# Transformer layer with delta-rule heads, convolution, latent attention and split-precision matmuls

A Trainium2 kernel in Tile, and a series of changes to it. Each change is traced through the code, then its result is given.

Weights stream from HBM through `raw` (four slots) and are split into `hi` and `lo` (three slots each), and `mm3` multiplies each pair in three matmuls accumulated in PSUM. Every `mm3` call advances a tick, and `tick` steps at most one due generator, so the delta-rule chains of the heads are interleaved with the weight matmuls. PE keeps the order in which the code writes its instructions (`manual_schedule`), while the other engines may take ready work in another order. Each head's `work` transposes its projections, forms a gram, solves a triangular system from 16-wide blocks upward, and applies the result to two 128-token chunks. Its SBUF tiles come from the pool `hd`, with two slots per tag except three for `qkv` and `zs` and one for `junk`.

## The inputs

The reference program's inputs, by name, type and shape:

~~~text
x: float32 [1, 256, 2048]
p: float32 [1, 1, 256, 256]
g_pre: float32 [1, 2048]
w_in: float32 [1, 2048, 18464]
b_gate: float32 [1, 4096]
w_conv_qkv: float32 [1, 4, 6144]
a_log: float32 [1, 16]
dt_bias: float32 [1, 16]
g_dn_out: float32 [1, 128]
w_dw: float32 [1, 31, 2048]
b_dw: float32 [1, 2048]
ln_g: float32 [1, 2048]
ln_b: float32 [1, 2048]
w_br_a: float32 [1, 2048, 2048]
w_br_b: float32 [1, 2048, 2048]
w_out: float32 [1, 2048, 2048]
g_post: float32 [1, 2048]
w_ple_gate: float32 [1, 2048, 2048]
w_ple_proj: float32 [1, 256, 2048]
g_ple: float32 [1, 2048]
positions_2: int32 [1, 256]
pre_norm_g_2: float32 [2048]
w_in_2: float32 [2048, 15424]
q_a_norm_g_2: float32 [512]
w_q_b_2: float32 [512, 3072]
kv_a_norm_g_2: float32 [512]
w_kv_b_2: float32 [512, 4096]
conv_w_2: float32 [3, 2048]
w_o_mla_2: float32 [2048, 2048]
w_o_conv_2: float32 [2048, 2048]
w_out_2: float32 [2048, 2048]
post_norm_g_2: float32 [2048]
~~~

## The kernel

This version passes the check below. Parts that the changes do not touch are left out, as marked.

~~~python
import math
from contextlib import ExitStack
import numpy as np
import concourse.bass as bass
import concourse.tile as tile
from concourse import mybir
F32 = mybir.dt.float32
F32R = mybir.dt.float32r
I32 = mybir.dt.int32
U8 = mybir.dt.uint8
AF = mybir.ActivationFunctionType
ALU = mybir.AluOpType
AX = mybir.AxisListType
P = 128
T = 256
D = 2048
NT = 16
H = 16
EPS = 1e-6
NEG = -1e30
KW = 31
PADW = KW - 1
SCALE = 1.0 / math.sqrt(192.0)
VEC = {}
NVEC = 0
# ... lines 26 to 32 left out
MAT = {}
for _i, _n in enumerate(("ident", "perm")):
    MAT[_n] = _i * P
NMAT = 8 * P
SEG = {}
for _i, _n in enumerate(("ub", "cb0", "cb1", "cfull", "cend", "neg")):
    SEG[_n] = _i * P
LEVELS = (16, 32)
NMASK = len(LEVELS) + 1
def _mats():
    a = np.arange(P)
    r, c = a[:, None], a[None, :]
    hr, hc = r // 64, c // 64
    m = np.zeros((P, NMAT), np.float32)
    def put(name, v):
        b = MAT[name] if name in MAT else 2 * P + SEG[name]
        m[:, b:b + P] = v
    put("ident", r == c)
    put("perm", (r ^ 32) == c)
    ub = (hr == hc) & (r <= c)
    put("ub", ub)
    put("cb0", np.where(ub, -1.0, 0.0))
    put("cb1", np.where(c < 64, np.where((r > c) & (r < 64), 1.0, 0.0), np.where(ub, -1.0, 0.0)))
    put("cfull", r <= c)
    put("cend", r > c)
    put("neg", np.where(c >= r, 0.0, NEG))
    k = np.zeros((P, NMASK, P), np.float32)
    for i, s in enumerate(LEVELS):
        k[:, i] = (r // (2 * s) == c // (2 * s)) & (r % (2 * s) >= s) & (c % (2 * s) < s)
    k[:, NMASK - 1] = (r < 64) & (c >= 64)
    am = np.zeros((P, 3, P), np.float32)
    am[:, 0] = np.where(c <= r, 0.0, NEG)
    am[:, 2] = am[:, 0]
    b = np.zeros((P, P + 32), np.float32)
    b[:, 0:P] = r // 16 == c // 16
    b[:, P:P + 16] = r % 16 == c[:, :16]
    b[:, P + 16:] = 1.0 - b[:, P:P + 16]
    return b, m, k.reshape(P, NMASK * P), am.reshape(P, 3 * P)
GAP = 5
AHEAD = 1
RATES = (0.22, 0.3, 0.35)
def _order():
    seq = lambda n, *js: [(n, j) for j in js]
    o = seq("w_glu", 0) + [("w_ba", None)] + seq("w_glu", *range(1, 8)) + seq("w_head", *range(H))
    for n in ("w_ga", "w_ya", "w_gb", "w_zb", "w_yb", "w_out"):
        o += seq(n, *range(4))
    o += seq("w_pp", 0, 1) + seq("w_pg", *range(4)) + seq("w_lat", 0, 1) + [("w_kr", None)] + seq("w_zm", 0)
    for g in range(4):
        o += seq("w_qr", g // 2) if g % 2 == 0 else []
        o += seq("w_v", g) + seq("w_nope", 2 * g, 2 * g + 1)
        o += seq("w_zm", g + 1) if g < 3 else []
    o += seq("w_gm", *range(4)) + seq("w_om", *range(4)) + seq("w_cv", *range(NT))
    for n in ("w_gc", "w_oc", "w_o2"):
        o += seq(n, *range(4))
    return o
class Build:
    def __init__(self, ctx, tc, i, o):
        self.tc, self.nc, self.i, self.o = tc, tc.nc, i, o
        pool = lambda name, bufs, **kw: ctx.enter_context(tc.tile_pool(name=name, bufs=bufs, **kw))
        self.main = pool("main", 1)
        self.rawp = pool("raw", 4)
        self.hlp = pool("hl", 3)
        self.small = pool("small", 2)
        self.psd = pool("psd", 4, space=bass.MemoryType.PSUM)
        self.pss = pool("pss", 4, space=bass.MemoryType.PSUM)
        self.dram = pool("dram", 2, space=bass.MemoryType.DRAM)
        self.now = 0
        self.active, self.waiting = [], []
# ... lines 101 to 104 left out
        for n, j in _order():
            w = i[n] if j is None else i[n][j]
            if len(w.shape) == 2:
                w = w.unsqueeze(0)
            for c in range(w.shape[0]):
                wv = w[c].rearrange("p (k n) -> p k n", k=4)
                self.queue += [wv[:, 0:2], wv[:, 2:4]]
    def big(self, tag, dt=F32, w=T, name=None):
        return self.main.tile([P, NT, w], dt, tag=tag, name=name or tag)
    def vec(self, name, j=0, n=1):
        b = VEC[name] + j
        return self.vecs[:, b:b + n]
    def mat(self, name):
        return self.mats[:, MAT[name]:MAT[name] + P]
    def ps(self):
        t = self.pss.tile([P, 512], F32, tag="s", name="s")
        return t
    def consts(self):
        nc, i = self.nc, self.i
        self.vecs = self.main.tile([P, NVEC], F32, name="vecs")
        nc.scalar.dma_start(self.vecs[:, :NT], i["vecs"][:, :NT])
        nc.gpsimd.dma_start(self.vecs[:, NT:], i["vecs"][:, NT:])
        self.mats = self.main.tile([P, 2 * P], F32, name="mats")
        nc.gpsimd.dma_start(self.mats, i["mats"][:, 0:2 * P])
        self.masks = self.main.tile([P, NMASK, P], U8, name="masks")
        self.ones = self.main.tile([P, P], F32, name="ones")
        nc.vector.memset(self.ones, 1.0)
        self.mhalf = self.main.tile([P, 1], F32, name="mhalf")
        nc.vector.memset(self.mhalf, -0.5)
    def split(self, hi, lo, src):
        self.nc.scalar.copy(hi, src)
        self.nc.vector.tensor_tensor(out=lo, in0=src, in1=hi.bitcast(F32), op=ALU.subtract)
    def chain(self, gen, delay=0):
        self.waiting.append((self.now + delay, gen))
    def admit(self, force=False):
        while self.waiting and len(self.active) < self.limit and (force or self.waiting[0][0] <= self.now):
            self.active.append([self.now, self.waiting.pop(0)[1]])
    def step(self, c):
        try:
            n = next(c[1])
            c[0] = self.now + (GAP if n is None else n)
        except StopIteration:
            self.active.remove(c)
    def tick(self):
        self.now += 1
        self.admit()
        due = [c for c in self.active if c[0] <= self.now]
        if due:
            self.step(min(due, key=lambda c: c[0]))
        if self.conv_todo:
            self.conv_credit += self.conv_rate
            n = int(self.conv_credit)
            self.conv_credit -= n
            self.conv_run(n)
    def drain(self):
        self.admit(True)
        while self.active:
            self.step(min(self.active, key=lambda c: c[0]))
            self.admit(True)
    def load(self):
        w = self.queue.pop(0)
        raw = self.rawp.tile([P, 2, 512], F32, tag="raw", name="raw")
        self.nc.sync.dma_start(raw, w)
        hi = self.hlp.tile([P, 2, 512], F32R, tag="hi", name="hi")
        lo = self.hlp.tile([P, 2, 512], F32R, tag="lo", name="lo")
        if self.fine:
            for k in range(2):
                self.split(hi[:, k], lo[:, k], raw[:, k])
        else:
            self.split(hi, lo, raw)
        self.ready.append([(hi[:, k], lo[:, k]) for k in range(2)])
    fine = False
    def half(self):
        while len(self.ready) < 1 + AHEAD and self.queue:
            self.load()
        return self.ready.pop(0)
    def banks(self, n=2):
        b = []
        for _ in range(n):
            t = self.psd.tile([P, 2, T], F32, tag="pb", name="pb")
            b.append(t)
        return b
    def mm3(self, out, a, b, start, stop):
        mm = self.nc.tensor.matmul
        mm(out, a[0], b[0], start=start, stop=False, skip_group_check=True)
        mm(out, a[0], b[1], start=False, stop=False, skip_group_check=True)
        mm(out, a[1], b[0], start=False, stop=stop, skip_group_check=True)
        self.tick()
    def group(self, xs, nk=NT, tail=False):
        pb = self.banks()
        def unit(ws, k, ct):
            s = slice(ct * P, ct * P + P)
            x = xs[ct] if isinstance(xs, list) else xs
            self.mm3(pb[ct // 2][:, ct % 2], (ws[0][:, s], ws[1][:, s]), (x[0][:, k], x[1][:, k]),
                     k == 0 and ct % 2 == 0, k == nk - 1)
# ... lines 200 to 214 left out
    def column(self, xs):
        pb = self.banks(1)[0]
        for h in range(2):
            ws = self.half()
            for k8 in range(8):
                k = 8 * h + k8
                hi, lo = ws[k8 // 4]
                s = slice((k % 4) * P, (k % 4) * P + P)
                self.mm3(pb[:, 0], (hi[:, s], lo[:, s]), (xs[0][:, k], xs[1][:, k]), k == 0, k == NT - 1)
        return pb
    def square_into(self, acc, src, first):
        nc = self.nc
        n = src.shape[1]
        if first:
            nc.scalar.activation(acc[:, :n], src, AF.Square)
        else:
            q = self.small.tile([P, 2, T], F32, tag="t2", name="t2", bufs=3)
            nc.scalar.activation(q[:, :n], src, AF.Square)
            nc.vector.tensor_tensor(out=acc[:, :n], in0=acc[:, :n], in1=q[:, :n], op=ALU.add)
    def rms(self, acc, n):
        nc = self.nc
        nc.vector.tensor_tensor(out=acc[:, 0], in0=acc[:, 0], in1=acc[:, 1], op=ALU.add)
        q = self.ps()
        for c in range(2):
            nc.tensor.matmul(q[:, c:c + 1], acc[:, 0, c * P:c * P + P], self.ones[:, 0:1],
                             start=True, stop=True, skip_group_check=True)
        m = self.small.tile([P, 2], F32, tag="ms", name="ms")
        nc.vector.tensor_scalar(out=m, in0=q[:, 0:2], scalar1=1.0 / n, scalar2=EPS, op0=ALU.mult, op1=ALU.add)
        r = self.small.tile([P, 2], F32, tag="rr", name="rr")
        nc.gpsimd.tensor_tensor(out=r, in0=m, in1=self.mhalf.to_broadcast([P, 2]), op=ALU.pow)
        return r
    def spread(self, r, copy=True):
        nc = self.nc
        q = self.ps()
        for c in range(2):
            nc.tensor.matmul(q[:, c * P:c * P + P], r[:, c:c + 1].to_broadcast([P, P]), self.mat("ident"),
                             start=True, stop=True, skip_group_check=True)
        if not copy:
            return q[:, :T]
        rb = self.small.tile([P, T], F32, tag="rb", name="rb", bufs=3)
        nc.scalar.copy(rb, q[:, :T])
        return rb
    def bc(self, r, n):
        return r.unsqueeze(1).to_broadcast([P, n, T])
    def new_acc(self):
        a = self.small.tile([P, 2, T], F32, tag="acc", name="acc")
        return a
    def scaled_split(self, src, gname, hi, lo, ks=range(NT)):
        nc = self.nc
        for k in ks:
            t = self.small.tile([P, T], F32, tag="t1", name="t1")
            nc.scalar.activation(t, src[:, k], AF.Copy, scale=self.vec(gname, k))
            self.split(hi[:, k], lo[:, k], t)
    def normed_split(self, src, gname, rb, hi, lo):
        nc = self.nc
        for k in range(NT):
            t = self.small.tile([P, T], F32, tag="t1", name="t1")
            nc.vector.scalar_tensor_tensor(out=t, in0=src[:, k], scalar=self.vec(gname, k), in1=rb,
                                           op0=ALU.mult, op1=ALU.mult)
            self.split(hi[:, k], lo[:, k], t)
    def first_norm(self):
        nc = self.nc
        self.x0 = x = self.big("G1", name="x0")
        xi = self.i["x"].rearrange("p (k t) -> p k t", k=NT)
        for c in range(8):
            s = slice(2 * c, 2 * c + 2)
            nc.scalar.dma_start(x[:, s], xi[:, s])
        self.gh = (self.big("Oh", F32R, name="xgh"), self.big("Ol", F32R, name="xgl"))
        self.h = (self.big("Hh", F32R), self.big("Hl", F32R))
        self.scaled_split(x, "g_pre", *self.gh)
    def norm_chain(self):
        x = self.x0
        acc = self.new_acc()
        for c in range(8):
            self.square_into(acc, x[:, 2 * c:2 * c + 2], c == 0)
        yield 36
        self.r1 = self.rms(acc, D)
        yield 8
        self.rb1 = self.spread(self.r1)
        self.normed_split(x, "g_pre", self.rb1, *self.h)
    def glu(self, j, xs, scaled=False):
        nc = self.nc
        pb = self.group(xs)
        sg = self.small.tile([P, 2, T], F32, tag="t2", name="t2", bufs=3)
# ... lines 299 to 311 left out
    def conv_run(self, n):
        nc = self.nc
        for ct, k in self.conv_todo[:n]:
            src = self.u[:, ct, k:k + T]
            dst = self.cv[:, ct]
            w = self.vec("w_dw", ct * KW + k)
            if k == 0:
                nc.vector.tensor_scalar(out=dst, in0=src, scalar1=w, scalar2=self.vec("b_dw", ct),
                                        op0=ALU.mult, op1=ALU.add)
            else:
                nc.vector.scalar_tensor_tensor(out=dst, in0=src, scalar=w, in1=dst, op0=ALU.mult, op1=ALU.add)
        self.conv_todo = self.conv_todo[n:]
    def decay(self, pool, pb):
        nc = self.nc
        segs = pool.tile([P, 6 * P], F32, name="segs")
        mf = pool.tile([P, NMASK * P], F32, name="mf")
        nc.gpsimd.dma_start(segs, self.i["mats"][:, 2 * P:8 * P])
        nc.gpsimd.dma_start(mf, self.i["masks"])
        nc.gpsimd.dma_start(self.blk, self.i["blk"])
        nc.vector.tensor_copy(self.masks.rearrange("p a b -> p (a b)"), mf)
        seg = lambda n: segs[:, SEG[n]:SEG[n] + P]
        ba = pool.tile([P, T], F32, name="ba")
# ... lines 334 to 338 left out
        tk = pool.tile([P, 2, 32], F32, name="tk")
# ... lines 340 to 342 left out
        nc.scalar.activation(beta, tk[:, :, 0:16], AF.Sigmoid)
        row = lambda n: self.vec(n, 0, 16).unsqueeze(1).to_broadcast([P, 2, H])
        z = pool.tile([P, 2, H], F32, name="z")
        nc.vector.tensor_tensor(out=z, in0=tk[:, :, 16:32], in1=row("dt"), op=ALU.add)
        nz = pool.tile([P, 2, H], F32, name="nz")
        nc.vector.tensor_scalar(out=nz, in0=z, scalar1=-1.0, scalar2=None, op0=ALU.mult)
        nc.vector.tensor_tensor(out=nz, in0=nz, in1=z, op=ALU.min)
        e = pool.tile([P, 2, H], F32, name="e")
        nc.scalar.activation(e, nz, AF.Exp)
        ea = pool.tile([P, H], F32, name="ea")
        nc.scalar.activation(ea, self.vec("alog", 0, 16), AF.Exp)
        d = pool.tile([P, 2, H], F32, name="d")
        nc.vector.tensor_scalar(out=d, in0=e, scalar1=2.0, scalar2=None, op0=ALU.add)
        nc.vector.reciprocal(d, d)
        s = pool.tile([P, 2, H], F32, name="s_")
        nc.vector.tensor_tensor(out=s, in0=e, in1=d, op=ALU.mult)
        s2 = pool.tile([P, 2, H], F32, name="s2")
        nc.vector.tensor_tensor(out=s2, in0=s, in1=s, op=ALU.mult)
        a = pool.tile([P, 2, H], F32, name="a")
# ... lines 362 to 368 left out
        g = pool.tile([P, 2, H], F32, name="g")
        nc.vector.scalar_tensor_tensor(out=g, in0=a, scalar=-1.0, in1=ea.unsqueeze(1).to_broadcast([P, 2, H]),
                                       op0=ALU.mult, op1=ALU.mult)
        gf = g.rearrange("p c h -> p (c h)")
        yield 32
        q = self.ps()
        for n, name in enumerate(("cb0", "cb1", "cfull", "cend")):
            nc.tensor.matmul(q[:, 32 * n:32 * n + 32], seg(name), gf, start=True, stop=True,
                             skip_group_check=True)
        cb = pool.tile([P, 2, 2, H], F32, name="cb")
        nc.scalar.copy(cb.rearrange("p a c h -> p (a c h)"), q[:, 0:64])
        nc.scalar.activation(self.ex.rearrange("p a c h -> p (a c h)"), q[:, 64:128], AF.Exp)
        for h in range(0, H, 2):
            yield 16
            q = self.ps()
            for j in range(4):
                hh, c = h + j // 2, j % 2
                nc.tensor.matmul(q[:, j * P:j * P + P], g[:, c, hh:hh + 1].to_broadcast([P, P]), seg("ub"),
                                 start=True, stop=True, skip_group_check=True)
            qv = q.rearrange("p (h c t) -> p h c t", h=2, c=2)
            dst = self.dk[:, h:h + 2]
            for hf in range(2):
                s = slice(64 * hf, 64 * hf + 64)
                for c in range(2):
                    b = cb[:, hf, c, h:h + 2].unsqueeze(2).to_broadcast([P, 2, 64])
                    nc.vector.tensor_tensor(out=dst[:, :, c, s], in0=qv[:, :, c, s], in1=b, op=ALU.add)
            for hh in range(2):
                m = seg("neg").unsqueeze(1).to_broadcast([P, 2, P])
                nc.vector.tensor_tensor(out=dst[:, hh], in0=dst[:, hh], in1=m, op=ALU.add)
            nc.scalar.activation(dst, dst, AF.Exp)
    def head(self, wk, h):
        nc = self.nc
        mm = nc.tensor.matmul
        kw = dict(start=True, stop=True, skip_group_check=True)
        tl = lambda name, shape, **k: wk.tile([P] + shape, F32, tag=name, name=name, **k)
        half = lambda c: slice(c * P, c * P + P)
        ident = self.mat("ident")
        pb = self.group(self.h)
        qkv = tl("qkv", [3, T], bufs=3)
        zs = tl("zs", [T], bufs=3)
        src = (pb[0][:, 0], pb[0][:, 1], pb[1][:, 0])
        w = lambda i, j: self.vec("w_qkv", (i * H + h) * 4 + j)
# ... lines 411 to 418 left out
        def work():
# ... lines 420 to 424 left out
            for c in range(2):
                nc.tensor.transpose(t2[:, half(c)], qkv[:, 2, half(c)], ident)
            ss = tl("ss", [4])
            junk = tl("junk", [P], bufs=1)
            for j in (2, 3, 0, 1):
                nc.scalar.activation(junk, t1[:, half(j)], AF.Square, accum_out=ss[:, j:j + 1])
            nc.vector.tensor_scalar(out=ss, in0=ss, scalar1=EPS, scalar2=None, op0=ALU.add)
            rk = tl("rk", [2])
            nc.gpsimd.tensor_tensor(out=rk, in0=ss[:, 2:4], in1=self.mhalf.to_broadcast([P, 2]), op=ALU.pow)
            co = tl("co", [8])
            nk, ek, nb, ke, ng = co[:, 0:2], co[:, 2:4], co[:, 4:6], co[:, 6:7], co[:, 7:8]
            egc = self.ex[:, 0, 1, h:h + 1]
# ... lines 437 to 440 left out
            nc.vector.tensor_scalar(out=ng, in0=egc, scalar1=-1.0, scalar2=None, op0=ALU.mult)
            vs = qkv[:, 2].rearrange("p (c t) -> p c t", c=2)
            for c in range(2):
                nc.scalar.activation(vs[:, c], t2[:, half(c)], AF.Copy, scale=nk[:, c:c + 1])
            kend = tl("kend", [P])
            nc.scalar.activation(kend, t1[:, half(2)], AF.Copy, scale=ke)
            yield
            gr = self.ps()
            for c in range(2):
                mm(gr[:, 2 * c * P:2 * c * P + 2 * P].rearrange("p (a t) -> p a t", a=2), qkv[:, 1, half(c)],
                   qkv[:, 0:2, half(c)], **kw)
            nt = tl("nt", [2, P])
            pt = tl("pt", [2, P])
            for dst, off, sc in ((nt, 1, nb), (pt, 0, rk)):
                for c in range(2):
                    nc.vector.scalar_tensor_tensor(out=dst[:, c], in0=gr[:, half(2 * c + off)],
                                                   scalar=sc[:, c:c + 1], in1=self.dk[:, h, c],
                                                   op0=ALU.mult, op1=ALU.mult)
            self.grams += 1
            mask = lambda i: self.masks[:, i].unsqueeze(1).to_broadcast([P, 2, P])
            two = lambda q: q[:, 0:2 * P].rearrange("p (c t) -> p c t", c=2)
            ta, tt = tl("ta", [2, P]), tl("tt", [2, P])
            b16 = self.blk[:, 0:P]
            tmp = ta
            nc.vector.tensor_tensor(out=tmp, in0=nt, in1=b16.unsqueeze(1).to_broadcast([P, 2, P]), op=ALU.mult)
            dg = tl("dg", [2, 16])
            nc.vector.tensor_reduce(out=dg, in_=tmp.rearrange("p c (b i) -> p c i b", b=8), op=ALU.add, axis=AX.X)
            e16 = self.blk[:, P:P + 16].unsqueeze(1).to_broadcast([P, 2, 16])
            o16 = self.blk[:, P + 16:P + 32].unsqueeze(1).to_broadcast([P, 2, 16])
            nc.vector.tensor_tensor(out=dg, in0=dg, in1=o16, op=ALU.mult)
            nc.vector.tensor_tensor(out=dg, in0=dg, in1=e16, op=ALU.add)
            dd = self.dram.tile([P, 32], F32, tag="dd", name="dd")
            nc.gpsimd.dma_start(dd, dg.rearrange("p c i -> p (c i)"))
            bl = tl("bl", [16, 2, 16])
            nc.gpsimd.dma_start(bl.rearrange("p l c i -> p (l c i)"),
                                dd.rearrange("(b q) f -> b (q f)", b=8).unsqueeze(1).to_broadcast([8, 16, 512]))
            yield 12
            uu = tl("uu", [2, 16])
            nc.vector.tensor_copy(uu, e16)
            jk = tl("jk", [2, 16])
            for i in range(1, 16):
                for c in range(2):
                    nc.vector.scalar_tensor_tensor(out=jk[:, c, 0:i + 1], in0=uu[:, c, 0:i + 1], scalar=1.0,
                                                   in1=bl[:, 0:i + 1, c, i], op0=ALU.mult, op1=ALU.mult,
                                                   accum_out=uu[:, c, i:i + 1])
            nc.vector.tensor_tensor(
                out=tt.rearrange("p c (b i) -> p c b i", b=8), in0=uu.unsqueeze(2).to_broadcast([P, 2, 8, 16]),
                in1=b16.rearrange("p (b i) -> p b i", b=8).unsqueeze(1).to_broadcast([P, 2, 8, 16]), op=ALU.mult)
            yield 24
            def flip(dst, src):
                q = self.ps()
                for c in range(2):
                    nc.tensor.transpose(q[:, half(c)], src[:, c], ident)
                nc.scalar.copy(dst, two(q))
            def zed():
                q = self.ps()
                for c in range(2):
                    mm(q[:, half(c)], nt[:, c], ta[:, c], **kw)
                z = tl("z", [2, P])
                nc.scalar.copy(z, two(q))
                return z
            flip(ta, tt)
            yield
            for i in range(len(LEVELS)):
                z = zed()
                yield
                q = self.ps()
                for c in range(2):
                    mm(q[:, half(c)], tt[:, c], z[:, c], **kw)
                nc.vector.copy_predicated(ta, mask(i), two(q))
                yield
                flip(tt, ta)
                yield
            z = zed()
            yield
            q = self.ps()
            for c in range(2):
                mm(q[:, half(c)], z[:, c], tt[:, c], **kw)
            nc.vector.copy_predicated(tt, mask(len(LEVELS)), two(q))
            yield
            vn = tl("vn", [2, P])
            q = self.ps()
            mm(q[:, :P], tt[:, 0], vs[:, 0], **kw)
            nc.scalar.activation(vn[:, 0], q[:, :P], AF.Copy, scale=ek[:, 0:1])
            yield
            q = self.ps()
            mm(q[:, :P], kend, vn[:, 0], **kw)
            st = tl("st", [P])
            nc.scalar.copy(st, q[:, :P])
            yield
            q = self.ps()
            mm(q[:, :P], qkv[:, 1, P:], st, **kw)
            mm(q[:, P:2 * P], qkv[:, 0, P:], st, **kw)
            nc.vector.scalar_tensor_tensor(out=vs[:, 1], in0=q[:, :P], scalar=ng, in1=vs[:, 1],
                                           op0=ALU.mult, op1=ALU.add)
            on = ta
            nc.scalar.activation(on[:, 1], q[:, P:2 * P], AF.Copy, scale=egc)
            yield
            q = self.ps()
            mm(q[:, :P], tt[:, 1], vs[:, 1], **kw)
            nc.scalar.activation(vn[:, 1], q[:, :P], AF.Copy, scale=ek[:, 1:2])
            yield
            q = self.ps()
            for c in range(2):
                mm(q[:, half(c)], pt[:, c], vn[:, c], **kw)
            nc.vector.tensor_tensor(out=on[:, 1], in0=q[:, P:2 * P], in1=on[:, 1], op=ALU.add)
            nc.scalar.copy(on[:, 0], q[:, :P])
            so = tl("so", [2])
            junk = tl("junk", [P], bufs=1)
            for c in range(2):
                nc.scalar.activation(junk, on[:, c], AF.Square, accum_out=so[:, c:c + 1])
            sq = tl("sqq", [2])
            nc.vector.tensor_scalar(out=sq, in0=ss[:, 0:2], scalar1=EPS * P, scalar2=None, op0=ALU.mult)
            nc.vector.scalar_tensor_tensor(out=so, in0=so, scalar=1.0 / P, in1=sq, op0=ALU.mult, op1=ALU.add)
            f = tl("f", [2])
            nc.gpsimd.tensor_tensor(out=f, in0=so, in1=self.mhalf.to_broadcast([P, 2]), op=ALU.pow)
            for c in range(2):
                nc.scalar.activation(on[:, c], on[:, c], AF.Copy, scale=f[:, c:c + 1])
            yield 12
            q = self.ps()
            for c in range(2):
                nc.tensor.transpose(q[:, half(c)], on[:, c], ident)
            oo = nt.rearrange("p c t -> p (c t)")
            nc.vector.scalar_tensor_tensor(out=oo, in0=q[:, :T], scalar=self.vec("g_dn"), in1=zs,
                                           op0=ALU.mult, op1=ALU.mult)
            self.split(self.oa[0][:, h], self.oa[1][:, h], oo)
        self.chain(work(), 22)
    def gate(self, dst, j, bias=None, pb=None):
        nc = self.nc
        pb = pb or self.group(self.h)
        for t in range(4):
            k = 4 * j + t
            if bias is None:
                if t % 2 == 0:
                    nc.scalar.activation(dst[:, k:k + 2], pb[t // 2], AF.Sigmoid)
            else:
                nc.scalar.activation(dst[:, k], pb[t // 2][:, t % 2], AF.Sigmoid, bias=self.vec("b_gate", bias + k))
    def gated(self, xs, dst, j):
        pb = self.group(xs)
        for b in range(2):
            s = slice(4 * j + 2 * b, 4 * j + 2 * b + 2)
            self.nc.vector.tensor_tensor(out=dst[:, s], in0=pb[b], in1=dst[:, s], op=ALU.mult)
    def merged(self, xs, gate, other, dst, j):
        nc = self.nc
        pb = self.group(xs, tail=(j == 3))
        for b in range(2):
            s = slice(4 * j + 2 * b, 4 * j + 2 * b + 2)
            t = self.small.tile([P, 2, T], F32, tag="t2", name="t2", bufs=3)
            nc.vector.tensor_tensor(out=t, in0=pb[b], in1=gate[:, s], op=ALU.mult)
            nc.vector.tensor_tensor(out=t, in0=t, in1=other[:, s], op=ALU.add)
            self.split(dst[0][:, s], dst[1][:, s], t)
    def layernorm(self):
        nc = self.nc
        cv = self.cv
        acc = self.new_acc()
        nc.gpsimd.tensor_tensor(out=acc, in0=cv[:, 0:2], in1=cv[:, 2:4], op=ALU.add)
        for c in range(2, 8):
            nc.gpsimd.tensor_tensor(out=acc, in0=acc, in1=cv[:, 2 * c:2 * c + 2], op=ALU.add)
        yield 40
        q = self.ps()
        for a in range(2):
            nc.tensor.matmul(q[:, :T], self.ones, acc[:, a], start=(a == 0), stop=(a == 1))
        mb = self.small.tile([P, T], F32, tag="rb", name="rb", bufs=3)
# ... lines 604 to 619 left out
    def z_b(self, j, dst):
        nc = self.nc
        pb = self.group(self.h, tail=(j == 3))
        for b in range(2):
            s = slice(4 * j + 2 * b, 4 * j + 2 * b + 2)
            t = self.small.tile([P, 2, T], F32, tag="t2", name="t2", bufs=3)
            nc.scalar.activation(t, pb[b], AF.Silu)
            nc.vector.tensor_tensor(out=t, in0=t, in1=self.cv[:, s], op=ALU.mult)
            self.split(dst[0][:, s], dst[1][:, s], t)
    def project(self, xs, gname, m):
        nc = self.nc
        acc = self.new_acc()
        for j in range(4):
            pb = self.group(xs, tail=(j == 3))
            for b in range(2):
                k = 4 * j + 2 * b
                self.square_into(acc, pb[b], k == 0)
                for t in range(2):
                    nc.scalar.activation(m[:, k + t], pb[b][:, t], AF.Copy, scale=self.vec(gname, k + t))
        return acc
# ... lines 640 to 647 left out
                    s = slice(ct * P, ct * P + P)
                    self.mm3(pb[ct // 2][:, ct % 2], (hi[:, s], lo[:, s]), (self.ph[:, k], self.pl[:, k]),
                             k == 0 and ct % 2 == 0, k == 1)
            for b in range(2):
                n = 4 * j + 2 * b
                nc.scalar.copy(e[:, n:n + 2], pb[b])
    def block1(self):
        nc, i, tc = self.nc, self.i, self.tc
        self.first_norm()
        self.u = self.big("XU", w=T + PADW, name="u")
        nc.gpsimd.memset(self.u[:, :, 0:PADW], 0.0)
        self.cv = self.big("C", name="cv")
        self.blk = self.main.tile([P, P + 32], F32, name="blk")
        self.beta = self.main.tile([P, 2, H], F32, name="beta")
        self.ex = self.main.tile([P, 2, 2, H], F32, name="ex")
        self.chain(self.norm_chain())
        self.glu(0, self.gh, True)
        self.drain()
        self.dk = self.big("G1", name="dk").rearrange("p h (c t) -> p h c t", c=2)
        with tc.tile_pool(name="dec", bufs=1) as pool:
            self.chain(self.decay(pool, self.column(self.gh)))
            self.conv_rate = RATES[0]
            for j in range(1, 8):
                self.glu(j, self.h)
            self.drain()
        self.oa = (self.big("Oh", F32R, name="oah"), self.big("Ol", F32R, name="oal"))
        with tc.tile_pool(name="hd", bufs=2) as wk:
            self.conv_rate = RATES[1]
            for h in range(H):
                self.head(wk, h)
            self.conv_rate = RATES[2]
            pb = self.group(self.h)
            while self.grams < H:
                self.step(min(self.active, key=lambda c: c[0]))
                self.admit(True)
            ga = self.big("G1", name="ga")
            self.gate(ga, 0, 0, pb)
            for j in range(1, 4):
                self.gate(ga, j, 0)
            self.drain()
        with tc.tile_pool(name="gt", bufs=1) as wk:
            gb = wk.tile([P, NT, T], F32, name="gb")
            for j in range(4):
                self.gated(self.oa, ga, j)
            self.conv_run(len(self.conv_todo))
            self.chain(self.layernorm())
            for j in range(4):
                self.gate(gb, j, 16)
            self.drain()
            uo = (self.big("Oh", F32R, name="uoh"), self.big("Ol", F32R, name="uol"))
            for j in range(4):
                self.z_b(j, uo)
            mx = (self.big("Hh", F32R, name="mxh"), self.big("Hl", F32R, name="mxl"))
            for j in range(4):
                self.merged(uo, gb, ga, mx, j)
        x = self.big("XU", name="x1")
        nc.sync.dma_start(x, i["x"].rearrange("p (k t) -> p k t", k=NT))
        m = self.big("C", name="m")
        e = self.big("G1", name="e")
        xs = (self.big("Oh", F32R, name="x1h"), self.big("Ol", F32R, name="x1l"))
        with tc.tile_pool(name="pl", bufs=1) as pool:
            pt = pool.tile([P, 2, T], F32, name="pt")
            nc.sync.dma_start(pt, self.i["p"].rearrange("p (k t) -> p k t", k=2))
            self.ph = pool.tile([P, 2, T], F32R, name="ph")
            self.pl = pool.tile([P, 2, T], F32R, name="pl")
            self.split(self.ph, self.pl, pt)
            acc = self.project(mx, "g_post", m)
            def post():
                r = self.rms(acc, D)
                yield 7
                rb = self.spread(r)
                for c in range(8):
                    s = slice(2 * c, 2 * c + 2)
                    nc.vector.tensor_tensor(out=m[:, s], in0=m[:, s], in1=self.bc(rb, 2), op=ALU.mult)
                    nc.vector.tensor_tensor(out=x[:, s], in0=x[:, s], in1=m[:, s], op=ALU.add)
                    self.split(xs[0][:, s], xs[1][:, s], x[:, s])
# ... lines 724 to 727 left out
        for j in range(4):
            pb = self.group(xs, tail=(j == 3))
            for b in range(2):
                k = 4 * j + 2 * b
                t = self.small.tile([P, 2, T], F32, tag="t2", name="t2", bufs=3)
# ... lines 733 to 747 left out
    def second_norm(self):
        nc = self.nc
        x, acc = self.x2, self.acc2
        for c in range(8):
            self.square_into(acc, x[:, 2 * c:2 * c + 2], c == 0)
        yield 61
        r = self.rms(acc, D)
        yield 7
        self.rb2 = self.spread(r)
        self.x2d = self.dram.tile([P, NT, T], F32, name="x2d", bufs=1)
        nc.gpsimd.dma_start(self.x2d, x)
        self.normed_split(x, "pre2", self.rb2, *self.h)
    def tables(self, pool, cos, sin):
        nc = self.nc
        cos32 = 1.5 * 2.0 ** 23
        pi = pool.tile([P, T], I32, tag="rp", name="posi")
        nc.gpsimd.dma_start(pi, self.i["pos"])
        ang = pool.tile([P, T], F32, tag="kx", name="ang")
        nc.vector.tensor_copy(ang, pi)
        nc.vector.tensor_scalar(out=ang, in0=ang, scalar1=self.vec("invf"), scalar2=None, op0=ALU.mult)
        n = pool.tile([P, T], F32, tag="kx", name="n")
        nh = pool.tile([P, T], F32, tag="rp", name="nh")
        def rnd(dst, src, magic):
            nc.vector.tensor_scalar(out=dst, in0=src, scalar1=magic, scalar2=None, op0=ALU.add)
            nc.vector.tensor_scalar(out=dst, in0=dst, scalar1=magic, scalar2=None, op0=ALU.subtract)
# ... lines 773 to 789 left out
    def rope(self, pool, dst, x, tabs):
        nc = self.nc
        q = self.ps()
        nc.tensor.matmul(q[:, :T], self.mat("perm"), x, start=True, stop=True)
        t = pool.tile([P, T], F32, tag="rp", name="rp")
        nc.vector.tensor_tensor(out=t, in0=q[:, :T], in1=tabs[1], op=ALU.mult)
        nc.vector.tensor_tensor(out=dst, in0=x, in1=tabs[0], op=ALU.mult)
        nc.vector.tensor_tensor(out=dst, in0=dst, in1=t, op=ALU.add)
    def attend(self, wk, h, qn, kn, qr, kr):
        nc = self.nc
        mm = nc.tensor.matmul
        kw = dict(skip_group_check=True)
        half = lambda c: slice(c * P, c * P + P)
        rows = slice(64 * (h % 2), 64 * (h % 2) + 64)
        tl = lambda name, shape, **k: wk.tile([P] + shape, F32, tag=name, name=name, **k)
        yield 6
        q = self.ps()
        mm(q[:, 0:P], qn[:, half(0)], kn[:, half(0)], start=True, stop=False, **kw)
        mm(q[:, 0:P], qr[rows, half(0)], kr[rows, half(0)], start=False, stop=True, **kw)
        mm(q[:, P:3 * P], qn[:, half(1)], kn, start=False, stop=False, **kw)
        mm(q[:, P:3 * P], qr[rows, half(1)], kr[rows], start=False, stop=True, **kw)
        sc = tl("sc", [3 * P])
        nc.vector.scalar_tensor_tensor(out=sc, in0=q[:, :3 * P], scalar=SCALE, in1=self.am, op0=ALU.mult, op1=ALU.add)
        mx = tl("mx", [2])
        ls = tl("ls", [2])
        parts = (slice(0, P), slice(P, 3 * P))
        for c in range(2):
            nc.vector.tensor_reduce(out=mx[:, c:c + 1], in_=sc[:, parts[c]], op=ALU.max, axis=AX.X)
        nc.vector.tensor_scalar(out=mx, in0=mx, scalar1=-1.0, scalar2=None, op0=ALU.mult)
        for c in range(2):
            nc.scalar.activation(sc[:, parts[c]], sc[:, parts[c]], AF.Exp, bias=mx[:, c:c + 1],
                                 accum_out=ls[:, c:c + 1])
        nc.vector.reciprocal(ls, ls)
        for c in range(2):
# ... lines 824 to 827 left out
        for c in range(3):
            nc.tensor.transpose(q[:, half(c)], sc[:, half(c)], self.mat("ident"))
        pt = tl("pt", [3 * P])
        nc.scalar.copy(pt, q[:, :3 * P])
        yield 6
        q = self.ps()
        v = self.v[:, :, h * P:h * P + P]
        mm(q[:, :T], v[:, 0], pt[:, :T], start=True, stop=False, **kw)
        mm(q[:, P:T], v[:, 1], pt[:, T:], start=False, stop=True, **kw)
        o = tl("oo", [T])
        nc.vector.tensor_tensor(out=o, in0=q[:, :T], in1=self.zs[:, h], op=ALU.mult)
        self.split(self.at[0][:, h], self.at[1][:, h], o)
    def block2(self):
# ... lines 841 to 843 left out
        with tc.tile_pool(name="at1", bufs=1) as wk1, tc.tile_pool(name="at2", bufs=2) as wk:
            cos = wk1.tile([P, T], F32, name="cos")
            sin = wk1.tile([P, T], F32, name="sin")
            tabs = (cos, sin)
            self.am = wk1.tile([P, 3 * P], F32, name="am")
            self.chain(self.second_norm())
            qk = [None, None]
            def latent(n, pb):
                if n == 0:
                    yield 11
                t = wk.tile([P, 4, T], F32, tag="qkn", name="qkn")
# ... lines 855 to 869 left out
                self.split(qk[n][0], qk[n][1], t)
            pb = self.group(self.gh, tail=True)
            nc.gpsimd.dma_start(self.am, i["amask"])
            self.chain(latent(0, pb))
            pb = self.group(self.gh, tail=True)
            self.drain()
            self.tables(wk, cos, sin)
            self.chain(latent(1, pb))
            pb = self.column(self.gh)
            kr = wk1.tile([P, T], F32, name="kr")
            def k_rope(pb):
                kx = wk.tile([P, T], F32, tag="kx", name="kx")
                nc.vector.tensor_tensor(out=kx, in0=pb[:, 0], in1=self.rb2, op=ALU.mult)
                yield 6
                self.rope(wk, kr, kx, tabs)
            self.chain(k_rope(pb))
            self.zs = self.big("G1", name="zs")
            self.v = self.main.tile([P, 2, D], F32, tag="C", name="v")
            self.at = (self.big("Oh", F32R, name="ath"), self.big("Ol", F32R, name="atl"))
            def z_mla(j):
                pb = self.group(self.h)
                for b in range(2):
                    nc.scalar.activation(self.zs[:, 4 * j + 2 * b:4 * j + 2 * b + 2], pb[b], AF.Silu)
            def q_rope(qr, pb):
                for t in range(4):
                    kx = wk.tile([P, T], F32, tag="kx", name="kx")
                    nc.scalar.copy(kx, pb[t // 2][:, t % 2])
                    yield 4
                    self.rope(wk, qr[:, t], kx, tabs)
            z_mla(0)
            self.drain()
            for hg in range(4):
                if hg % 2 == 0:
                    qr = wk1.tile([P, 4, T], F32, tag="qr", name="qr")
# ... lines 904 to 913 left out
                for h2 in range(2):
                    h0 = 4 * hg + 2 * h2
                    pb = self.group([qk[0], qk[0], qk[1], qk[1]], 4)
                    qkn = wk.tile([P, 4, T], F32, tag="qkn", name="qkn")
# ... lines 918 to 933 left out
        with tc.tile_pool(name="cb", bufs=2) as wk:
            for ct in range(NT):
                pb = self.group(self.h)
                tl = lambda name: wk.tile([P, T], F32, tag=name, name=name)
                ci, u, a, z = tl("ci"), tl("u2"), tl("a2"), tl("z2")
                nc.scalar.copy(ci, pb[0][:, 0])
                nc.vector.tensor_tensor(out=u, in0=pb[0][:, 1], in1=ci, op=ALU.mult)
# ... lines 941 to 966 left out
def body(tc, i, o):
    with ExitStack() as ctx:
        b = Build(ctx, tc, i, o)
        b.consts()
        with tc.manual_schedule(engines={mybir.EngineType.PE}):
            b.block1()
            b.block2()
def _pack(w, cols=None):
    if cols is not None:
        w = w[:, cols]
    kc, ng = w.shape[0] // 512, w.shape[1] // 512
    return np.ascontiguousarray(w.reshape(kc, 4, P, ng, 512).transpose(3, 0, 2, 1, 4).reshape(ng, kc, P, 2048))
def _column(w):
    return np.ascontiguousarray(w.reshape(NT, P, P).transpose(1, 0, 2).reshape(P, NT * P))
def _tiles(starts):
    return np.concatenate([np.arange(s, s + P) for s in starts])
def _chan(a):
    return a.reshape(-1, P, a.shape[-1] if a.ndim == 2 else 1).transpose(1, 0, 2).reshape(P, -1)
def _arrays(x):
# ... lines 986 to 988 left out
    a["p"] = np.ascontiguousarray(x["p"][0, 0].T.reshape(2, P, T).transpose(1, 0, 2).reshape(P, 2 * T))
    a["pos"] = np.ascontiguousarray(np.broadcast_to(x["positions_2"][0].astype(np.int32, copy=False), (P, T)))
    w = x["w_in"][0]
    zz, gl, zb, gt = 6144, 8224, 12320, 14368
# ... lines 993 to 1022 left out
    part = {
# ... lines 1024 to 1029 left out
        "invf": np.tile(invf, 4).reshape(P, 1),
        "sgn": np.tile(np.repeat(np.array([-1.0, 1.0], np.float32), 32), 2).reshape(P, 1),
    }
    a["vecs"] = np.ascontiguousarray(np.concatenate([part[n] for n in VEC], axis=1))
    a["blk"], a["mats"], a["masks"], a["amask"] = _mats()
    return a
def kernel(**inputs):
    import concourse.bacc as _bacc
    from concourse.bass_utils import run_bass_kernel_spmd as _run
    arrays = _arrays(inputs)
    nc = _bacc.Bacc("TRN2", target_bir_lowering=False, num_devices=1)
    i = {}
    for n, v in arrays.items():
        i[n] = nc.dram_tensor(f"in_{n}", v.shape, mybir.dt.from_np(v.dtype), kind="ExternalInput").ap()
    o = {"out": nc.dram_tensor("out_x", (P, NT * T), F32, kind="ExternalOutput").ap()}
# ... lines 1045 to 1050 left out
~~~

## The check

Each version is built for the chip and then run in the instruction-level simulator with its race detector on. The run must end, and the outputs must be finite and agree with the reference within bounds. A version can fail by a data race (a PSUM bank conflict among them), a semaphore race, a deadlock, NaN or inf, wrong values, a read of memory that it has not written, or a refusal by the build. The simulator fills memory that was never written with NaN and refuses most reads of bytes that still belong to an earlier tile. Tile gives a tile its slot at its first write; tiles of one tag take their slots in the order in which the code first writes them, while other ready work may be reordered; a deadlock over slots is found when the kernel is built.

## Change 1, to the kernel above

~~~diff
--- before.py
+++ after.py
@@ -69,6 +69,8 @@
     b[:, P + 16:] = 1.0 - b[:, P:P + 16]
     return b, m, k.reshape(P, NMASK * P), am.reshape(P, 3 * P)
 GAP = 5
+FINE = True
+WAIT = 40
 AHEAD = 1
 RATES = (0.22, 0.3, 0.35)
 def _order():
@@ -486,7 +488,7 @@
             nc.vector.tensor_tensor(
                 out=tt.rearrange("p c (b i) -> p c b i", b=8), in0=uu.unsqueeze(2).to_broadcast([P, 2, 8, 16]),
                 in1=b16.rearrange("p (b i) -> p b i", b=8).unsqueeze(1).to_broadcast([P, 2, 8, 16]), op=ALU.mult)
-            yield 24
+            yield WAIT
             def flip(dst, src):
                 q = self.ps()
                 for c in range(2):
@@ -673,6 +675,7 @@
         self.oa = (self.big("Oh", F32R, name="oah"), self.big("Ol", F32R, name="oal"))
         with tc.tile_pool(name="hd", bufs=2) as wk:
             self.conv_rate = RATES[1]
+            self.fine = FINE
             for h in range(H):
                 self.head(wk, h)
             self.conv_rate = RATES[2]
~~~

This change names the wait after the diagonal-block solve and raises it from 24 to 40 ticks, and sets `self.fine` before the heads so that `load` splits weights in halves. Two things are to be checked: whether each `hd` tile of a longer-lived head chain is released without waiting on PE work queued behind its successor, and whether the two half splits fill all of `hi` and `lo`.

Counted from a head's `ss` step, the yields put the gram at tick 5, `uu` at 17, the first `flip` at 57, the `pt` product thirteen default yields later at 122, and the last transposes at 134. The heads' groups start 64 ticks apart: 16 `k` times 4 `ct`. `self.limit` is 2, so `admit` takes head h+2's chain only after head h's has ended, and its first write of `nt` and `ta` comes after head h uses both as `oo` and `on` at 134; head h's other two-slot tiles end by 122. `qkv` and `zs`, with three slots, end by 134, and head h+3 writes them after its group, at 170 for heads 0 and 1 and earlier for later heads.

Head h's transposes therefore stand ahead of head h+2's chain in PE order, and need none of the later heads' new tiles. `junk` is held across four squares of `t1`, then by a new tile across two squares of `on`, with no PE step inside either hold. No wait closes.

`hi`, `lo` and `raw` are `[P, 2, 512]`. The loop `for k in range(2)` calls `split` on index 0 and 1, each writing 512 columns of `hi` and `lo`, so all 1024 are written, and `ready` names exactly these two slices.

Verdict: it passes the check.

Result: the version passed the check.

## Change 2, on top of change 1

~~~diff
--- before.py
+++ after.py
@@ -468,23 +468,20 @@
             dg = tl("dg", [2, 16])
             nc.vector.tensor_reduce(out=dg, in_=tmp.rearrange("p c (b i) -> p c i b", b=8), op=ALU.add, axis=AX.X)
             e16 = self.blk[:, P:P + 16].unsqueeze(1).to_broadcast([P, 2, 16])
-            o16 = self.blk[:, P + 16:P + 32].unsqueeze(1).to_broadcast([P, 2, 16])
-            nc.vector.tensor_tensor(out=dg, in0=dg, in1=o16, op=ALU.mult)
-            nc.vector.tensor_tensor(out=dg, in0=dg, in1=e16, op=ALU.add)
             dd = self.dram.tile([P, 32], F32, tag="dd", name="dd")
-            nc.gpsimd.dma_start(dd, dg.rearrange("p c i -> p (c i)"))
+            nc.scalar.dma_start(dd, dg.rearrange("p c i -> p (c i)"))
             bl = tl("bl", [16, 2, 16])
-            nc.gpsimd.dma_start(bl.rearrange("p l c i -> p (l c i)"),
+            nc.scalar.dma_start(bl.rearrange("p l c i -> p (l c i)"),
                                 dd.rearrange("(b q) f -> b (q f)", b=8).unsqueeze(1).to_broadcast([8, 16, 512]))
-            yield 12
             uu = tl("uu", [2, 16])
-            nc.vector.tensor_copy(uu, e16)
+            nc.gpsimd.tensor_copy(uu, e16)
             jk = tl("jk", [2, 16])
-            for i in range(1, 16):
-                for c in range(2):
-                    nc.vector.scalar_tensor_tensor(out=jk[:, c, 0:i + 1], in0=uu[:, c, 0:i + 1], scalar=1.0,
-                                                   in1=bl[:, 0:i + 1, c, i], op0=ALU.mult, op1=ALU.mult,
-                                                   accum_out=uu[:, c, i:i + 1])
+            for l in range(15):
+                n = 15 - l
+                nc.gpsimd.tensor_tensor(out=jk[:, :, l + 1:], in0=bl[:, l, :, l + 1:],
+                                        in1=uu[:, :, l:l + 1].to_broadcast([P, 2, n]), op=ALU.mult)
+                nc.gpsimd.tensor_tensor(out=uu[:, :, l + 1:], in0=uu[:, :, l + 1:], in1=jk[:, :, l + 1:],
+                                        op=ALU.add)
             nc.vector.tensor_tensor(
                 out=tt.rearrange("p c (b i) -> p c b i", b=8), in0=uu.unsqueeze(2).to_broadcast([P, 2, 8, 16]),
                 in1=b16.rearrange("p (b i) -> p b i", b=8).unsqueeze(1).to_broadcast([P, 2, 8, 16]), op=ALU.mult)
@@ -548,7 +545,6 @@
             nc.vector.tensor_tensor(out=on[:, 1], in0=q[:, P:2 * P], in1=on[:, 1], op=ALU.add)
             nc.scalar.copy(on[:, 0], q[:, :P])
             so = tl("so", [2])
-            junk = tl("junk", [P], bufs=1)
             for c in range(2):
                 nc.scalar.activation(junk, on[:, c], AF.Square, accum_out=so[:, c:c + 1])
             sq = tl("sqq", [2])
@@ -688,6 +684,7 @@
             for j in range(1, 4):
                 self.gate(ga, j, 0)
             self.drain()
+        self.fine = False
         with tc.tile_pool(name="gt", bufs=1) as wk:
             gb = wk.tile([P, NT, T], F32, name="gb")
             for j in range(4):
~~~

This change moves the 16-wide solve to GpSimd, its DMAs to the scalar queue, drops the `dg` masking, `yield 12` and the second `junk` tile, and clears `self.fine` after the heads. Two things are to be checked: whether the loop over `l` uses only entries of `bl` valid without masking, and whether `junk`, with one slot, is released before PE reaches work needing the next head's `junk`.

In `bl`, row `l` of a block's `dg` stands at index `l`, and the masking replaced only the entry `i == l` by 1. Pass `l` reads `bl[:, l, :, l + 1:]`, so only `i > l`; the diagonal's 1 used to add the `e16` entry that `uu` starts from, which the new loop keeps. The values are the same.

`junk` has `bufs=1` and is now written by the squares of `t1` and again by the squares of `on`. From head 0's `ss` step at tick 0, its gram and solve stand at 5, its first `flip` at 45 (`WAIT` is 40), and its `pt` product 13 yields of 5 later, at 110. Head 1 starts at 64, so its first `flip` stands at 109, ahead of that product in the fixed PE order.

The circle: head 1's `flip` needs `tt`, hence `nt`, whose scales follow `rk` and `ss`. That `ss` needs the one `junk` slot. Head 0 keeps it until it squares `on`, which needs the product at 110, and PE cannot pass 109. Heads 1 and 2 then fill both `uu` slots, and weights stop behind PE.

Verdict: it deadlocks.

Result: the version deadlocked.

~~~text
DeadlockException: Deadlock detected!
Tile uu_4317 (needed by I-4318, InstTensorCopy from kernel.py::477) is waiting for a slot of tag 'uu' (without tag= or offset=, a tile's tag is its name) of pool 'hd' (bufs=2); all of that tag's slots are held by uu_3420, uu_3868.
Tile junk_3355 (needed by I-3356, InstActivation from kernel.py::432) is waiting for a slot of tag 'junk' (without tag= or offset=, a tile's tag is its name) of pool 'hd' (bufs=1); all of that tag's slots are held by junk_2966.
Tile hi_3764 (needed by I-3766, InstTensorCopy from kernel.py::137) is waiting for a slot of tag 'hi' (without tag= or offset=, a tile's tag is its name) of pool 'hl' (bufs=3); all of that tag's slots are held by hi_3601, hi_3662, hi_3720.
[cut]
~~~

## Change 3, on top of change 1

This one passes the check and is taken as given; a later change starts from it.

~~~diff
--- before.py
+++ after.py
@@ -688,6 +688,7 @@
             for j in range(1, 4):
                 self.gate(ga, j, 0)
             self.drain()
+        self.fine = False
         with tc.tile_pool(name="gt", bufs=1) as wk:
             gb = wk.tile([P, NT, T], F32, name="gb")
             for j in range(4):
~~~

## Change 4, to the kernel above

~~~diff
--- before.py
+++ after.py
@@ -466,23 +466,20 @@
             dg = tl("dg", [2, 16])
             nc.vector.tensor_reduce(out=dg, in_=tmp.rearrange("p c (b i) -> p c i b", b=8), op=ALU.add, axis=AX.X)
             e16 = self.blk[:, P:P + 16].unsqueeze(1).to_broadcast([P, 2, 16])
-            o16 = self.blk[:, P + 16:P + 32].unsqueeze(1).to_broadcast([P, 2, 16])
-            nc.vector.tensor_tensor(out=dg, in0=dg, in1=o16, op=ALU.mult)
-            nc.vector.tensor_tensor(out=dg, in0=dg, in1=e16, op=ALU.add)
             dd = self.dram.tile([P, 32], F32, tag="dd", name="dd")
-            nc.gpsimd.dma_start(dd, dg.rearrange("p c i -> p (c i)"))
+            nc.scalar.dma_start(dd, dg.rearrange("p c i -> p (c i)"))
             bl = tl("bl", [16, 2, 16])
-            nc.gpsimd.dma_start(bl.rearrange("p l c i -> p (l c i)"),
+            nc.scalar.dma_start(bl.rearrange("p l c i -> p (l c i)"),
                                 dd.rearrange("(b q) f -> b (q f)", b=8).unsqueeze(1).to_broadcast([8, 16, 512]))
-            yield 12
             uu = tl("uu", [2, 16])
-            nc.vector.tensor_copy(uu, e16)
+            nc.gpsimd.tensor_copy(uu, e16)
             jk = tl("jk", [2, 16])
-            for i in range(1, 16):
-                for c in range(2):
-                    nc.vector.scalar_tensor_tensor(out=jk[:, c, 0:i + 1], in0=uu[:, c, 0:i + 1], scalar=1.0,
-                                                   in1=bl[:, 0:i + 1, c, i], op0=ALU.mult, op1=ALU.mult,
-                                                   accum_out=uu[:, c, i:i + 1])
+            for l in range(15):
+                n = 15 - l
+                nc.gpsimd.tensor_tensor(out=jk[:, :, l + 1:], in0=bl[:, l, :, l + 1:],
+                                        in1=uu[:, :, l:l + 1].to_broadcast([P, 2, n]), op=ALU.mult)
+                nc.gpsimd.tensor_tensor(out=uu[:, :, l + 1:], in0=uu[:, :, l + 1:], in1=jk[:, :, l + 1:],
+                                        op=ALU.add)
             nc.vector.tensor_tensor(
                 out=tt.rearrange("p c (b i) -> p c b i", b=8), in0=uu.unsqueeze(2).to_broadcast([P, 2, 8, 16]),
                 in1=b16.rearrange("p (b i) -> p b i", b=8).unsqueeze(1).to_broadcast([P, 2, 8, 16]), op=ALU.mult)
@@ -546,7 +543,6 @@
             nc.vector.tensor_tensor(out=on[:, 1], in0=q[:, P:2 * P], in1=on[:, 1], op=ALU.add)
             nc.scalar.copy(on[:, 0], q[:, :P])
             so = tl("so", [2])
-            junk = tl("junk", [P], bufs=1)
             for c in range(2):
                 nc.scalar.activation(junk, on[:, c], AF.Square, accum_out=so[:, c:c + 1])
             sq = tl("sqq", [2])
@@ -685,6 +681,7 @@
             for j in range(1, 4):
                 self.gate(ga, j, 0)
             self.drain()
+        self.fine = False
         with tc.tile_pool(name="gt", bufs=1) as wk:
             gb = wk.tile([P, NT, T], F32, name="gb")
             for j in range(4):
~~~

This change rewrites the diagonal-block solve as GpSimd updates of `uu`, issues its DMAs from the scalar queue, removes the `dg` masking, `yield 12` and the second `junk` tile, and assigns `self.fine`. Two things are to be checked: whether the one-slot `junk` can pass between overlapping head chains in the fixed PE order, and whether the updates of `uu` give the old loop's result from unmasked `bl`.

`junk` has one slot, and its only remaining tile is written first by the squares of `t1` and last by the squares of `on`. Counted from head 0's `ss` step, a head has its gram and solve at tick 5, its first `flip` at 29 and its `pt` product 65 ticks later, at 94. Heads start 64 ticks apart, and `tick` steps one chain, the earlier on a tie.

Head 1 ties with head 0 at 64 and again at 94, so its first `flip` falls at 95 and its product at 160. Head 2 starts at 128 and its `flip` falls at 157. In PE order that `flip` precedes head 1's product. It needs `tt`, built from `nt`, whose scales follow `rk` and `ss`; this `ss` needs `junk`; head 1 holds it until its `on` exists; `on` needs the product at 160, behind 157. The circle is closed. Heads 2 and 3 take both `uu` slots meanwhile.

The `uu` updates read `bl[:, l, :, l + 1:]`, entries above the diagonal that the masking left unchanged, and start from `e16`, so their values hold. `self.fine` was already `False`.

Verdict: it deadlocks.

Result: the version deadlocked.

~~~text
DeadlockException: Deadlock detected!
Tile uu_4697 (needed by I-4698, InstTensorCopy from kernel.py::475) is waiting for a slot of tag 'uu' (without tag= or offset=, a tile's tag is its name) of pool 'hd' (bufs=2); all of that tag's slots are held by uu_3825, uu_4258.
Tile junk_3762 (needed by I-3763, InstActivation from kernel.py::430) is waiting for a slot of tag 'junk' (without tag= or offset=, a tile's tag is its name) of pool 'hd' (bufs=1); all of that tag's slots are held by junk_3338.
Tile hi_4074 (needed by I-4076, InstTensorCopy from kernel.py::135) is waiting for a slot of tag 'hi' (without tag= or offset=, a tile's tag is its name) of pool 'hl' (bufs=3); all of that tag's slots are held by hi_3923, hi_3960, hi_4019.
[cut]
~~~

## Change 5, on top of change 3

~~~diff
--- before.py
+++ after.py
@@ -468,23 +468,20 @@
             dg = tl("dg", [2, 16])
             nc.vector.tensor_reduce(out=dg, in_=tmp.rearrange("p c (b i) -> p c i b", b=8), op=ALU.add, axis=AX.X)
             e16 = self.blk[:, P:P + 16].unsqueeze(1).to_broadcast([P, 2, 16])
-            o16 = self.blk[:, P + 16:P + 32].unsqueeze(1).to_broadcast([P, 2, 16])
-            nc.vector.tensor_tensor(out=dg, in0=dg, in1=o16, op=ALU.mult)
-            nc.vector.tensor_tensor(out=dg, in0=dg, in1=e16, op=ALU.add)
             dd = self.dram.tile([P, 32], F32, tag="dd", name="dd")
-            nc.gpsimd.dma_start(dd, dg.rearrange("p c i -> p (c i)"))
+            nc.scalar.dma_start(dd, dg.rearrange("p c i -> p (c i)"))
             bl = tl("bl", [16, 2, 16])
-            nc.gpsimd.dma_start(bl.rearrange("p l c i -> p (l c i)"),
+            nc.scalar.dma_start(bl.rearrange("p l c i -> p (l c i)"),
                                 dd.rearrange("(b q) f -> b (q f)", b=8).unsqueeze(1).to_broadcast([8, 16, 512]))
-            yield 12
             uu = tl("uu", [2, 16])
-            nc.vector.tensor_copy(uu, e16)
+            nc.gpsimd.tensor_copy(uu, e16)
             jk = tl("jk", [2, 16])
-            for i in range(1, 16):
-                for c in range(2):
-                    nc.vector.scalar_tensor_tensor(out=jk[:, c, 0:i + 1], in0=uu[:, c, 0:i + 1], scalar=1.0,
-                                                   in1=bl[:, 0:i + 1, c, i], op0=ALU.mult, op1=ALU.mult,
-                                                   accum_out=uu[:, c, i:i + 1])
+            for l in range(15):
+                n = 15 - l
+                nc.gpsimd.tensor_tensor(out=jk[:, :, l + 1:], in0=bl[:, l, :, l + 1:],
+                                        in1=uu[:, :, l:l + 1].to_broadcast([P, 2, n]), op=ALU.mult)
+                nc.gpsimd.tensor_tensor(out=uu[:, :, l + 1:], in0=uu[:, :, l + 1:], in1=jk[:, :, l + 1:],
+                                        op=ALU.add)
             nc.vector.tensor_tensor(
                 out=tt.rearrange("p c (b i) -> p c b i", b=8), in0=uu.unsqueeze(2).to_broadcast([P, 2, 8, 16]),
                 in1=b16.rearrange("p (b i) -> p b i", b=8).unsqueeze(1).to_broadcast([P, 2, 8, 16]), op=ALU.mult)
~~~

This change replaces the solve's accumulating vector loop with GpSimd multiply-add pairs, moves the `dd` and `bl` DMAs to the scalar queue, and drops the `dg` masking and `yield 12`. Two things are to be checked: whether the new loop reads only entries of `bl` that the masking left unchanged, and whether the scalar-queue DMAs and the earlier PE order leave no cycle of waits between head chains.

`bl[:, l, c, i]` holds row `l` of the block's `dg`, and the masking changed only `i == l`, to 1. The new loop runs 15 passes, `l` from 0 to 14, and reads `bl[:, l, :, l + 1:]`, so only `i > l`. `uu` starts as `e16`, and at pass `l` its column `l` already has every smaller pass added. The old sum is the same, its diagonal 1 supplying `e16`, so no masked entry is read.

The `bl` DMA reads `dd`. The Trainium skill's page "DMA: Bandwidth & Descriptors" says that one queue does not order two DMAs, so the tracked dependency on `dd` makes the second wait for the first's completion; that wait leads back through `dg` to the gram step and the `ss` step. The gram stands at tick 5, the first `flip` at 45, the `pt` product at 110 and the last transposes at 122.

Head h+2 starts at 128, after head h's last use of any tile. Head h+1's `flip` at 109 precedes head h's product at 110, but its `junk` waits only for earlier squares, the last of them head h's of `t1` and head h-1's of `on`, all fed by earlier PE work. No circle forms.

Verdict: it passes the check.

Result: the version passed the check.

## Change 6, to the kernel above

~~~diff
--- before.py
+++ after.py
@@ -546,7 +546,6 @@
             nc.vector.tensor_tensor(out=on[:, 1], in0=q[:, P:2 * P], in1=on[:, 1], op=ALU.add)
             nc.scalar.copy(on[:, 0], q[:, :P])
             so = tl("so", [2])
-            junk = tl("junk", [P], bufs=1)
             for c in range(2):
                 nc.scalar.activation(junk, on[:, c], AF.Square, accum_out=so[:, c:c + 1])
             sq = tl("sqq", [2])
~~~

This change removes the second `junk` allocation in `work`, so that the output squares write the tile that the `ss` squares used. Two things are to be checked: whether one head's hold on the single `junk` slot ends without needing PE work queued behind work that needs the next head's `ss`, and whether nothing reads `junk` between its two uses.

`junk` is allocated with `bufs=1`, and one tile now spans from the squares of `t1` to the squares of `on`. Counted from head 0's `ss` step, a head has its gram at tick 5, `uu` at 17, its first `flip` at 41 and its `pt` product 13 yields of 5 later, at 106. Heads start 64 ticks apart; `tick` steps one chain, the earlier on a tie.

Head 1 loses ties at 81 and 106, so its `flip` falls at 107 and its product at 172. Head 2 starts at 128 without a tie, and its `flip` falls at 169, ahead of head 1's product in PE order. The `flip` needs `tt`, from `nt`, whose scales follow `rk` and `ss`. That `ss` needs `junk`, which head 1 keeps until it squares `on`; `on` needs the product at 172; PE stands at 169. The circle is closed. Copies of `e16` for heads 2 and 3 fill both `uu` slots, and the weight slots fill behind PE.

Nothing reads `junk`: both uses take only `accum_out`, so the values were never at risk.

Verdict: it deadlocks.

Result: the version deadlocked.

~~~text
DeadlockException: Deadlock detected!
Tile uu_4753 (needed by I-4754, InstTensorCopy from kernel.py::479) is waiting for a slot of tag 'uu' (without tag= or offset=, a tile's tag is its name) of pool 'hd' (bufs=2); all of that tag's slots are held by uu_3877, uu_4311.
Tile junk_3758 (needed by I-3759, InstActivation from kernel.py::430) is waiting for a slot of tag 'junk' (without tag= or offset=, a tile's tag is its name) of pool 'hd' (bufs=1); all of that tag's slots are held by junk_3324.
Tile hi_4108 (needed by I-4110, InstTensorCopy from kernel.py::135) is waiting for a slot of tag 'hi' (without tag= or offset=, a tile's tag is its name) of pool 'hl' (bufs=3); all of that tag's slots are held by hi_3957, hi_3998, hi_4056.
[cut]
~~~
